# A change to a kernel

A Trainium2 kernel in raw Bass. Each change is traced through the code before it is run; then its result is given, and at the end why.

## The inputs

From the reference program:

~~~python
D_MODEL = 1024
BATCH = 1
SEQ = 512
DEPTH = 2
N_EVEN = (DEPTH + 1) // 2
N_ODD = DEPTH // 2
ALPHA = (2 * DEPTH) ** 0.25
BETA = (8 * DEPTH) ** -0.25
LN_EPS = 1e-5
SC_WIDTH = D_MODEL
SC_KERNEL = 3
SSM_INNER = D_MODEL
SSM_HEADDIM = 64
SSM_HEADS = SSM_INNER // SSM_HEADDIM
SSM_GROUPS = 2
SSM_STATE = 128
SSM_CONV = 4
SSM_CHUNK = 128
SSM_XBC = SSM_INNER + 2 * SSM_GROUPS * SSM_STATE
MIX0_IN = 3 * SC_WIDTH + SSM_INNER + SSM_XBC + SSM_HEADS
MIX0_OUT = SC_WIDTH + SSM_INNER
FOX_HEADS = 16
FOX_HEADDIM = D_MODEL // FOX_HEADS
FOX_WIDTH = FOX_HEADS * FOX_HEADDIM
FOX_IN = 3 * FOX_WIDTH + FOX_HEADS
FOX_BLOCK = 128
D_FF = 2816
FFN_KERNEL = 3
N_MIXERS = 2
N_ATTN_LAYERS = (DEPTH + N_MIXERS - 1) // N_MIXERS
N_GMLP_LAYERS = DEPTH // N_MIXERS
HEAD_DIM = 64
N_HEADS = D_MODEL // HEAD_DIM
N_KV_HEADS = N_HEADS // 4
KV_GROUP = N_HEADS // N_KV_HEADS
Q_WIDTH = N_HEADS * HEAD_DIM
KV_WIDTH = N_KV_HEADS * HEAD_DIM
QKV_WIDTH = Q_WIDTH + 2 * KV_WIDTH
GRID_W = 64
def setup_inputs(seed=0):
    out = dict(first_inputs(seed))
    for name, value in second_inputs(seed + 1).items():
        if name != "x":
            out[name + "_2"] = value
    return out
def setup_inputs(seed=0):
    import zlib
    import numpy as np
    out = dict(_drawn_inputs(seed))
    spreads = {}
    factors = {'ssm_conv_b': 8.0,
     'ssm_d': 3.624,
     'ssm_norm_g': 8.0,
     'ffn_conv_b': 8.0,
     'norm1_g_2': 3.237,
     'attn_q_norm_g_2': 8.0,
     'attn_k_norm_g_2': 8.0,
     'gmlp_b_in_2': 8.0,
     'gmlp_ln_g_2': 5.559,
     'gmlp_ln_b_2': 44.852,
     'gmlp_b_s_2': 5.918}
    for name, (base, spread) in spreads.items():
        noise = np.random.default_rng([zlib.crc32(name.encode()), seed]).standard_normal(out[name].shape)
        drawn = base * np.exp(spread * noise) if base else spread * noise
        out[name] = __import__('jax').numpy.asarray(drawn.astype(out[name].dtype))
    for name, factor in factors.items():
        out[name] = (out[name] * factor).astype(out[name].dtype)
    return out
~~~

## The kernel

This version passes the check below. Parts that the changes do not touch are left out, as marked.

~~~python
from contextlib import ExitStack
import numpy as np
import concourse.bass as bass
from concourse import mybir
F32 = mybir.dt.float32
F32R = mybir.dt.float32r
ALU = mybir.AluOpType
ACT = mybir.ActivationFunctionType
AX = mybir.AxisListType
P = 128
T = 512
NT = T // P
D = 1024
KD = D // P
# ... lines 15 to 20 left out
HD = 64
# ... lines 22 to 36 left out
QT = (0, 2, 3, 1)
# ... lines 38 to 65 left out
SMALL_AFTER, FORGET_AFTER, CUM_AFTER = 3, 8, 11
# ... lines 67 to 72 left out
def host_constants():
# ... lines 74 to 88 left out
    onehot = np.zeros((P, 16), np.float32)
# ... lines 90 to 95 left out
def build_in(ctx, nc, a, out):
# ... lines 97 to 102 left out
    def at(name, shape, offset, dt=F32):
        return nc.alloc_sbuf_tensor_at(name, shape, dt, offset=offset)
    def take(name, shape, dt=F32):
        words = int(np.prod(shape[1:]))
        t = at(name, shape, cursor[0], dt)
        cursor[0] += (4 * words + 31) // 32 * 32
        assert cursor[0] <= base + 4 * slab_words, (name, cursor[0] - base - 4 * slab_words)
        return t
# ... lines 111 to 114 left out
    xhi = take("xhi", [P, KD, T], F32R)
    xlo = take("xlo", [P, KD, T], F32R)
    act_at = cursor[0]
    ahi = take("ahi", [P, 2, 2, T], F32R)
    alo = take("alo", [P, 2, 2, T], F32R)
    xres = take("xres", [P, NT, D])
    arena_at = cursor[0]
    ARENA = 86 * KB
    take("arena", [P, ARENA])
    def arena(name, shape, kb):
        assert kb * KB + int(np.prod(shape[1:])) <= ARENA, name
        return at(name, shape, arena_at + 1024 * kb)
    def scratch(name, shape, kb, dt=F32):
        assert kb * KB + int(np.prod(shape[1:])) <= 32 * KB, name
        return at(name, shape, xt_at + 1024 * kb, dt)
    def actmem(name, shape, kb):
        assert kb * KB + int(np.prod(shape[1:])) <= 16 * KB, name
        return at(name, shape, act_at + 1024 * kb)
    consts = take("consts", [P, 4, P])
    ident, tri, ones, cmask = (consts[:, i] for i in range(4))
    NTAB = 6
    tab = take("tab", [P, NTAB * P])
# ... lines 137 to 142 stand in the diff
    nscale = take("nscale", [P, 4, KD])
    stats = take("stats", [P, NT, 6, 6])
    mv = take("mv", [P, NT, 2])
    sumsq = take("sumsq", [P, NT, 2])
    std = take("std", [P, NT])
    rstd = take("rstd", [P, NT])
    std2 = take("std2", [P, NT])
    rstd2 = take("rstd2", [P, NT])
    eps_ln = take("eps_ln", [P, 2])
    warm = take("warm", [P, 8])
    rowst = take("rowst", [P, 3, 64])
    ps = ctx.enter_context(nc.psum_tensor("ps", [P, 8, 512], F32))
# ... lines 155 to 163 left out
    hb = actmem("hb", [P, 2, T], 0)
    pb = actmem("pb", [P, 2, T], 4)
    narrow = actmem("narrow", [P, T], 8)
    sm = actmem("sm", [P, 16, NT, 16], 12)
    gbuf = scratch("gbuf", [P, 16, P], 0)
    mbuf = scratch("mbuf", [P, 16, P], 8)
    xdt = [scratch("xdt0", [P, D], 16), actmem("xdt1", [P, D], 0)]
    xdd = [scratch("xdd0", [P, D], 20), actmem("xdd1", [P, D], 4)]
# ... lines 172 to 177 left out
    gb = actmem("gb", [P, 2, D], 0)
# ... lines 179 to 181 left out
    hid_ff = arena("hid_ff", [P, NFF, T], 0)
    gt = arena("gt", [P, 2, T], 44)
    ut = arena("ut", [P, 2, T], 48)
    gs = arena("gs", [P, 2, T], 52)
    acc = arena("acc", [P, 48, P], 56)
# ... lines 187 to 196 stand in the diff
    rinv_t = scratch("rinv_t", [P, T], 18)
    rdup = at("rdup", [P, NT, P], arena_at + 1024 * 84)
    pbuf = scratch("pbuf", [P, PSLOTS, T], 20)
    ptb1 = actmem("ptb1", [P, TSLOTS, T], 0)
    qT = arena("qT", [P, 8, T], 0)
# ... lines 202 to 210 left out
    sqb = actmem("sqb", [P, NT, T], 0)
    qn = actmem("qn", [P, T], 8)
    ra = actmem("ra", [P, T], 10)
    rb = actmem("rb", [P, T], 12)
    hsum = actmem("hsum", [P, 3, NT, 8], 14)
# ... lines 216 to 229 left out
    def sem(name):
        return ctx.enter_context(nc.semaphore(name))
    raw_in = [sem(f"raw_in{i}") for i in range(RING)]
    w_hi, w_lo = sem("w_hi"), sem("w_lo")
    unit_done = sem("unit_done")
    tile_done = sem("tile_done")
    a_hi, a_lo = sem("a_hi"), sem("a_lo")
    consts_in, small_in = sem("consts_in"), sem("small_in")
    ident_in, xa_in, xb_in = sem("ident_in"), sem("xa_in"), sem("xb_in")
    tab_zero, tab_in, tab_tp, tab_ready = sem("tab_zero"), sem("tab_in"), sem("tab_tp"), sem("tab_ready")
    prep = sem("prep")
    wf_hi, wf_lo, f_mm = sem("wf_hi"), sem("wf_lo"), sem("f_mm")
    narrow_mm, narrow_ev = sem("narrow_mm"), sem("narrow_ev")
    res_add, gated = sem("res_add"), sem("gated")
    stat_done, aggr_done, sq_done, std_done, rstd_done = (
        sem("stat_done"), sem("aggr_done"), sem("sq_done"), sem("std_done"), sem("rstd_done"))
    nrm_done, xt_tp, xt_ev, xt_hi, xt_lo = (
        sem("nrm_done"), sem("xt_tp"), sem("xt_ev"), sem("xt_hi"), sem("xt_lo"))
    gb_in, res_mul, res_done = sem("gb_in"), sem("res_mul"), sem("res_done")
    half_sq, rms_std, rms_rstd = sem("half_sq"), sem("rms_std"), sem("rms_rstd")
    xbc_aff, xbc_conv, xbc_silu = sem("xbc_aff"), sem("xbc_conv"), sem("xbc_silu")
    sc_h, sc_step, scb_done, z_done = sem("sc_h"), sem("sc_step"), sem("scb_done"), sem("z_done")
    dts, dta = sem("dt_dve"), sem("dt_act")
    tok_tp, tok_ev_a, tok_ev_d = sem("tok_tp"), sem("tok_ev_act"), sem("tok_ev_dve")
    cums_mm, ssd_off, ssd_g, ssd_r, ssd_d, ssd_e, ssd_cbm, ssd_m, ssd_x, ssd_mm, ssd_y, ssd_prev = (
        sem(n) for n in ("cums_mm", "ssd_off", "ssd_g", "ssd_r", "ssd_d", "ssd_e", "ssd_cbm", "ssd_m", "ssd_x", "ssd_mm",
                         "ssd_y", "ssd_prev"))
    gt_u, gt_sq, gt_std, gt_r, gt_n, gt_tp, gt_ev = (
        sem(n) for n in ("gate_u", "gate_sq", "gate_std", "gate_r", "gate_n", "gate_tp", "gate_ev"))
    ff_act, ff_dve = sem("ff_act"), sem("ff_dve")
# ... lines 260 to 266 stand in the diff
    at_rc, at_rv = sem("at_recip_copied"), sem("at_recip_value")
    q_sq, q_sum, q_std, q_step, v_ev, q1_copied, q1_sq, q1_step, bd_tp, bd_ev_a, bd_ev_d, qkg_in, q_tab = (
        sem(n) for n in ("q_sq", "q_sum", "q_std", "q_step", "v_ev", "q1_copied", "q1_sq", "q1_step", "build_tp",
                         "build_ev_act", "build_ev_dve", "qkg_in", "q_tab"))
    gate_out, gate_in = sem("gate_out"), sem("gate_in")
    relu_done, mlp_done = sem("relu_done"), sem("mlp_done")
    gu_ev, bb_in0, bb_in1, gv_add, gv_gelu, gv_stat, gv_aggr, gv_std, gv_rstd, gv_nrm = (
        sem(n) for n in ("gu_ev", "bb_in0", "bb_in1", "gv_add", "gv_gelu", "gv_stat", "gv_aggr", "gv_std",
                         "gv_rstd", "gv_nrm"))
    bb_in = [bb_in0, bb_in1]
    ws_in, bs_in, ws_tp, ws_ev, rs_mm, rs_ev, gm_mm, gm_k, gm_z, gm_uv = (
        sem(n) for n in ("ws_in", "bs_in", "ws_tp", "ws_ev", "rs_mm", "rs_ev", "gm_mm", "gm_k", "gm_z", "gm_uv"))
    out_in = sem("out_in")
# ... lines 280 to 354 left out
    def sp_load(sp, start, e, j, src, dst):
# ... lines 356 to 361 left out
        sp.dma_start(dst, src).then_inc(raw_in[s], 16)
    def sp_params(sp):
# ... lines 364 to 366 left out
        for i, name in enumerate(("ssm_dt_bias", "ssm_a_log", "ssm_d", "fox_b_f")):
            sp.dma_start(small[:, i], a[name].to_broadcast([P, 16])).then_inc(small_in, 16)
# ... lines 369 to 408 left out
    def _(sp):
# ... lines 410 to 439 left out
        sp.wait_ge(res_add, 60)
        sp.dma_start(y_out[:, :, 0:HALF], xres[:, :, 0:HALF]).then_inc(out_in, 16)
        for t in range(NT):
            sp.wait_ge(res_add, 60 + t + 1)
# ... lines 444 to 446 left out
    def _(pool):
        def lo_part(u, j):
            pool.wait_ge(w_hi, u + 1)
            pool.tensor_tensor(wlo[:, j], raw[:, j], whi[:, j].bitcast(F32), ALU.subtract).then_inc(w_lo, 1)
# ... lines 451 to 490 left out
    def act_whi(act, start, e, j):
# ... lines 492 to 499 left out
        act.activation(whi[:, s], raw[:, s], ACT.Copy).then_inc(w_hi, 1)
    AHEAD = 3
    def bank_f(j):
        return 4 + j % 4
    def act_params(act):
        load_x(act, 2, 0, xa_in)
        load_x(act, 2, 1, xb_in)
        act.dma_start(onehot[:], a["onehot"]).then_inc(consts_in, 16)
    TAB_LOADS = 16 * len(loads)
    def act_table(act):
        act.wait_ge(consts_in, 32)
        act.wait_ge(tab_tp, 1)
        act.activation(tab[:, 0:4 * P], ps[:, 0, :], ACT.Copy).then_inc(tab_ready, 1)
        act.wait_ge(tab_tp, 2)
        act.activation(tab[:, 4 * P:6 * P], ps[:, 1, 0:2 * P], ACT.Copy).then_inc(tab_ready, 1)
        act.wait_ge(small_in, 16 * 5)
        act.activation(wf_hi_t[:], wf_raw[:], ACT.Copy).then_inc(wf_hi, 1)
        act.wait_ge(tab_ready, 2)
    def act_xt(act, q, scale, bias):
        for k in range(KD):
# ... lines 520 to 522 left out
            act.activation(xf[:, k % 2], ps[:, k % 4], ACT.Identity, scale=scale(k), bias=bias(k)).then_inc(xt_ev, 1)
    def act_xbc(act):
        S = U0["xbc"]
# ... lines 526 to 533 left out
        def silu(e, j):
            act.wait_ge(xbc_conv, e * 3 + 3)
            dst = xbcT[:, e:e + 1] if isinstance(e, int) else xbcT[:, bass.ds(e, 1)]
            act.activation(dst, cv0[:, j % 2:j % 2 + 1], ACT.Silu).then_inc(xbc_silu, 1)
# ... lines 538 to 546 left out
    def act_narrow(act, q):
        act.wait_ge(narrow_mm, q + 1)
        act.activation(narrow[0:16], ps[0:16, 1], ACT.Copy).then_inc(narrow_ev, 1)
    def act_soft_exp(act, s_dve, s_act):
        act.wait_ge(s_dve, 3)
        act.activation(sm[:, 3], sm[:, 2], ACT.Exp, scale=-1.0).then_inc(s_act, 1)
    def act_soft_log(act, s_dve, s_act):
        act.wait_ge(s_dve, 4)
        act.activation(sm[:, 7], sm[:, 4], ACT.Ln).then_inc(s_act, 1)
    def act_scp(act):
        S = U0["scp"]
        with act.Fori(0, 4) as i:
            for j in range(RING):
                act_whi(act, S + AHEAD, i * RING + j, j)
                if j % 2:
                    act.wait_ge(unit_done, i * RING + (S + j + 1))
                    act.wait_ge(sc_step, i * 8 + (4 * (j // 2) + 1))
                    act.activation(hb[:, j // 2], ps[:, bank_f(j)], ACT.Copy).then_inc(sc_h, 1)
    def act_plain(act, name):
        S, n = U0[name], NUNITS[name]
        run(act, n, lambda e, j: act_whi(act, S + AHEAD, e, j))
    def act_z(act):
        S = U0["z"]
# ... lines 570 to 577 left out
    def act_ssd(act):
        for g in range(0, 12, 2):
            t, r = divmod(g, 3)
            act.wait_ge(tok_tp, g + 1)
            if r < 2:
                act.activation(xs_tok[:, t, r * HALF:(r + 1) * HALF], ps[:, g % 4], ACT.Copy).then_inc(tok_ev_a, 1)
            else:
                act.activation(b_tok[:, t], ps[:, g % 4, 0:256], ACT.Copy).then_inc(tok_ev_a, 1)
        act.wait_ge(dts, 15)
        act.activation(sm[:, 12], sm[:, 15], ACT.Exp).then_inc(dta, 1)
        act.activation(sm[:, 13], sm[:, 11], ACT.Exp).then_inc(dta, 1)
        act.activation(sm[:, 14], ps[:, 1, 64:128].rearrange("p (c h) -> p c h", c=NT), ACT.Exp).then_inc(dta, 1)
# ... lines 590 to 602 left out
    def act_out0_head(act, split, step):
# ... lines 604 to 608 left out
        act.activation(mv[:], sumsq[:], ACT.Sqrt, scale=1.0 / HALF, bias=eps_ln[:, 0:1]).then_inc(gt_std, 1)
        step(2, 2, 0, 0)
        step(3, 3, 0, 0)
        for k in range(KD):
            act.wait_ge(gt_tp, k + 1)
            act.activation(ya_yb[:, 8 + k], ps[:, 4 + k % 4], ACT.Copy, scale=col("normg", k)).then_inc(gt_ev, 1)
        act.wait_ge(gt_ev, 8)
    def act_first_splits(act, src):
        for m in range(2):
            act.activation(ahi[:, m], src[:, 2 * m:2 * m + 2], ACT.Copy).then_inc(a_hi, 1)
    def act_jit(act, name, src, after_h0=None, last=False, head=None):
        H, S, A = PAIRS[name], U0[name], A0[name]
        def split(m0, e, j, k0):
            k = k0 + e
            x = src[:, 2 * k:2 * k + 2] if isinstance(k, int) else src[:, bass.ds(e * 2 + 2 * k0, 2)]
            act.activation(ahi[:, (m0 + j) % 2], x, ACT.Copy).then_inc(a_hi, 1)
# ... lines 625 to 629 left out
        first = 2
        if head:
            head(act, split, step)
            first = 4
# ... lines 634 to 650 left out
    def load_gb(act, dst, g_ap, b_ap):
        act.dma_start(dst[:, 0], g_ap.to_broadcast([P, D])).then_inc(gb_in, 16)
        act.dma_start(dst[:, 1], b_ap.to_broadcast([P, D])).then_inc(gb_in, 16)
    def act_ln_std(act, r, t):
        act.wait_ge(aggr_done, NT * r + t + 1)
        act.activation(std[:, t:t + 1], mv[:, t, 1:2], ACT.Sqrt, bias=eps_ln[:, 0:1]).then_inc(std_done, 1)
# ... lines 657 to 664 left out
    def act_ffn(act, L):
        S, FA, FD = U0[f"up{L}"], 66 * L, 110 * L
        for lo, hi, ada in FFN_PARTS:
            if lo == 10:
                act_first_splits(act, hid_ff)
            with act.Fori(lo, hi) as i:
                for b in range(2):
# ... lines 672 to 674 left out
                    act.activation(gt[:, b], ps[:, bank_f(2 * b)], ACT.Identity, scale=col(f"cw{L}_2g", pr),
                                   bias=col(f"cb{L}g", pr)).then_inc(ff_act, 1)
                    if ada:
                        for s in range(2):
                            if lo == 0:
                                act.wait_ge(xt_lo, KD * (2 * L + 2))
                            if lo or b:
# ... lines 682 to 685 left out
                    if lo:
                        act.wait_ge(ff_dve, i * 10 + (FD + 5 * b - 5))
                    act.activation(ut[:, b], ps[:, bank_f(2 * b + 1)], ACT.Identity, scale=col(f"cw{L}_2u", pr),
                                   bias=col(f"cb{L}u", pr)).then_inc(ff_act, 1)
                    act.wait_ge(ff_dve, i * 10 + (FD + 5 * b + 2))
                    act.activation(gs[:, b], gt[:, b], ACT.Silu).then_inc(ff_act, 1)
# ... lines 692 to 703 stand in the diff
                act_soft_exp(act, fl_dve, fl_act)
            if e == FORGET_AFTER + 1:
                act_soft_log(act, fl_dve, fl_act)
    def act_attn(act, A, ptb, causal, hook=None, build=None):
        B, G = 64 * A, 32 * A
        def p_out(w):
            if w < 0:
                return
            N = (QT[w % 4] + 1) * P if causal else T
# ... lines 713 to 716 left out
            act.activation(ptb[:, z, 0:N], ps[:, TBANK, 0:N], ACT.Copy).then_inc(at_pt_a, 1)
        for g in range(32 + LAG):
# ... lines 719 to 721 left out
            if g < 32:
                N = (QT[g % 4] + 1) * P if causal else T
# ... lines 724 to 738 left out
    def act_rms_std(act, s, t, scale, bias):
        act.activation(std2[:, t:t + 1], sumsq[:, t, 1:2], ACT.Sqrt, scale=scale, bias=bias).then_inc(rms_std, 1)
    def act_rms_tail(act, s, r, name, early):
# ... lines 742 to 744 left out
        for t in range(NT):
            if t == 2 and early:
                act_next_whi(act, name, 2)
            act.wait_ge(res_add, 8 * r + 4 + t + 1)
# ... lines 749 to 752 left out
    def act_double_tail(act, r, name):
# ... lines 754 to 760 left out
        def norm(t, h):
            c = slice(h * HALF, (h + 1) * HALF)
            act.wait_ge(rms_rstd, t + 1)
            act.activation(nrm[:, t, c], xres[:, t, c], ACT.Copy, scale=rstd2[:, t:t + 1]).then_inc(nrm_done, 1)
# ... lines 765 to 780 left out
    def act_qkv(act):
        S = U0["qkv"]
        act.dma_start(cs[:], a["cs"].rearrange("(t p) a d -> p t a d", p=P)).then_inc(qkg_in, 16)
        act.dma_start(qkg[:, 0], a["attn_q_norm_g_2"].to_broadcast([P, HD])).then_inc(qkg_in, 16)
        act.dma_start(qkg[:, 1], a["attn_k_norm_g_2"].to_broadcast([P, HD])).then_inc(qkg_in, 16)
        for e in range(13):
            if e < 12:
                act_whi(act, S + AHEAD, e, e % 4)
            if e in (4, 8):
# ... lines 790 to 796 left out
                if hh == 0:
                    for t in range(NT):
                        act.activation(v2[:, t], ps[:, b0 + t, 256:512], ACT.Copy).then_inc(v_ev, 1)
                act.wait_ge(q_sum, 5 * hh + 4)
                act.activation(hsum[:, 1, :, 0:nh], hsum[:, 0, :, 0:nh], ACT.Sqrt, scale=1.0 / HD,
                               bias=eps_ln[:, 1:2]).then_inc(q_std, 1)
        for j in range(K_BUILDS):
            act.wait_ge(bd_tp, j + 1)
            act.activation(kT[:, j], ps[:, j], ACT.Copy).then_inc(bd_ev_a, 1)
        act.wait_ge(unit_done, END["qkv"])
        for t in range(NT):
            act.activation(q1raw[:, t], ps[:, 4 + t], ACT.Copy).then_inc(q1_copied, 1)
    def act_q1_std(act):
        act.wait_ge(q_sum, 14)
        act.activation(hsum[:, 1], hsum[:, 0], ACT.Sqrt, scale=1.0 / HD, bias=eps_ln[:, 1:2]).then_inc(q_std, 1)
    def act_build_at(act, g):
        p = g // 4 + 1
        if g % 4 == 0 and Q_FIRST <= p < 8:
            act.wait_ge(bd_tp, K_BUILDS + p + 1)
            act.activation(qT[:, p], ps[:, RBANK], ACT.Copy, scale=HD ** -0.5).then_inc(bd_ev_a, 1)
    def act_gate(act, s):
        act.wait_ge(gate_out, 64)
        act.dma_start(gate[:], gate_rows[s:s + 1].to_broadcast([P, D])).then_inc(gate_in, 16)
    def act_mlp(act, L):
        S = U0[f"mu{L}"]
        def unit(e, j):
# ... lines 823 to 827 left out
            act.activation(relu[:, j % 2], ps[:, bank_f(j)], ACT.Relu).then_inc(relu_done, 1)
# ... lines 829 to 836 left out
    def act_gv(act):
        S = U0["gv"]
# ... lines 839 to 848 left out
        for e in range(25):
            if e < 24:
                act_whi(act, S + AHEAD, e, e % 4)
            if e == 2:
                for b in range(4):
                    act.wait_ge(ws_tp, b + 1)
                    act.activation(wsT[:, 4 * b:4 * b + 4], ps[:, b], ACT.Copy).then_inc(ws_ev, 1)
            if e == 3:
                for b in range(4):
                    act.wait_ge(rs_mm, b + 1)
                    act.activation(rs_b[:, 4 * b:4 * b + 4], ps[:, b], ACT.Copy).then_inc(rs_ev, 1)
# ... lines 860 to 868 left out
        act.activation(std[:], mv[:, :, 1], ACT.Sqrt, bias=eps_ln[:, 1:2]).then_inc(gv_std, 1)
    def act_gu(act):
        S = U0["gu"]
        for e in range(NGM):
# ... lines 873 to 876 left out
            act.activation(ug[:, e % GU_SLOTS], ps[:, bank_f(e)], ACT.Gelu, bias=col("gbin", e)).then_inc(gu_ev, 1)
# ... lines 878 to 904 left out
    def _(act):
# ... lines 906 to 915 left out
        act.activation(sm[:, 8, 0], small[:, 1], ACT.Exp).then_inc(dta, 1)
# ... lines 917 to 929 left out
        act.activation(wf_hi_t[:], wf_raw[:], ACT.Copy).then_inc(wf_hi, 1)
        act_fox_qk(act)
        act_plain(act, "fv")
        act.wait_ge(unit_done, END["fv"])
        act.activation(ident_r[:], ident, ACT.Copy).then_inc(mask_ready, 1)
        act.activation(cmask_r[:], cmask, ACT.Copy).then_inc(mask_ready, 1)
# ... lines 936 to 948 left out
        def beside(g):
            if g == 4:
                act_q1_std(act)
            if g == 28:
                act.wait_ge(at_o, 12)
                act_first_splits(act, oT2)
        act_attn(act, 1, ptb2, False, hook=beside, build=lambda g: act_build_at(act, g))
        for s, (name, src) in enumerate((("o", oT2), ("md0", hid_mlp), ("go", vg), ("md1", hid_mlp))):
# ... lines 957 to 964 left out
            def squares(h, r=r, s=s):
                act_square(act, s + 1, h, lambda t: act.wait_ge(res_add, 8 * r + 4 * h + t + 1))
# ... lines 967 to 976 left out
    def dve_x_first(dve):
        for k in range(KD):
# ... lines 979 to 981 left out
            dve.tensor_tensor(xlo[:, k], ps[:, k % 4], xhi[:, k].bitcast(F32), ALU.subtract).then_inc(xt_lo, 1)
    def dve_xt(dve, q, resid=None):
        for k in range(KD):
# ... lines 985 to 987 left out
            dve.tensor_tensor(xlo[:, k], xf[:, k % 2], xhi[:, k].bitcast(F32), ALU.subtract).then_inc(xt_lo, 1)
            if resid is not None:
                dve_resid(dve, resid, k)
    def dve_xbc(dve):
        with dve.Fori(0, 3) as i:
            for j in range(4):
                c, src = cv0[:, j % 2], ps[:, bank_f(j)]
                dve.wait_ge(xbc_aff, i * 4 + (j + 1))
                for k in range(3):
                    d = k + 1
                    if k:
# ... lines 999 to 1005 stand in the diff
            n[0] += 1
            dve.wait_ge(s_dve, n[0])
        dve.wait_ge(f_mm, base_mm)
        step(dve.tensor_tensor(sm[:, 0], ps[:, 0, 0:64].rearrange("p (c h) -> p c h", c=NT),
# ... lines 1010 to 1021 stand in the diff
        step(dve.tensor_tensor(sm[:, 7], sm[:, 7], sm[:, 3], ALU.mult))
        if positive:
            step(dve.scalar_tensor_tensor(dst, sm[:, 0], 0.0, sm[:, 7], ALU.max, ALU.add))
        else:
            step(dve.scalar_tensor_tensor(dst, sm[:, 0], 0.0, sm[:, 7], ALU.min, ALU.subtract))
        return n[0]
    def dve_scp(dve):
        with dve.Fori(0, 4) as i:
            for b in range(2):
# ... lines 1031 to 1033 left out
                dve.tensor_tensor(p, ps[:, bank_f(2 * b):bank_f(2 * b) + 1], hb[:, b:b + 1], ALU.mult).then_inc(sc_step, 1)
# ... lines 1035 to 1042 left out
    def dve_scb(dve):
        S = U0["scb"]
        dve.wait_ge(sc_step, 33)
        def unit(e, j):
            dve.wait_ge(unit_done, e + (S + 1))
            y = ya_yb[:, bass.ds(e, 1)]
            dve.tensor_tensor(y, ps[:, bank_f(j):bank_f(j) + 1], y, ALU.mult).then_inc(scb_done, 1)
# ... lines 1050 to 1054 left out
    def dve_ssd(dve):
# ... lines 1056 to 1063 left out
        dve.tensor_copy(sm[:, 11], ps[:, 1, 0:64].rearrange("p (c h) -> p c h", c=NT)).then_inc(dts, 1)
# ... lines 1065 to 1072 left out
        def inputs(c):
            dve.tensor_tensor(gbuf[:], tri.unsqueeze(1).to_broadcast([P, 16, P]),
                              sm[:, 10, c].unsqueeze(2).to_broadcast([P, 16, P]), ALU.mult).then_inc(ssd_g, 1)
# ... lines 1076 to 1078 left out
            dve.tensor_tensor(heads(xdt[c % 2][:]), heads(xs_tok[:, c]), bc_h(sm[:, 9, c]), ALU.mult).then_inc(ssd_x, 1)
# ... lines 1080 to 1082 left out
            dve.tensor_tensor(heads(xdd[c % 2][:]), heads(xdt[c % 2][:]), bc_h(sm[:, 12, c]), ALU.mult).then_inc(ssd_x, 1)
        inputs(0)
        for c in range(NT):
# ... lines 1086 to 1094 left out
            dve.tensor_tensor(cbm[:], ps[:, 0, 0:256].rearrange("p (g t) -> p g t", g=2),
                              tri.unsqueeze(1).to_broadcast([P, 2, P]), ALU.mult).then_inc(ssd_cbm, 1)
# ... lines 1097 to 1102 left out
            for g in range(2):
                dve.wait_ge(ssd_e, 2 * c + g + 1)
                dve.tensor_tensor(mbuf[:, 8 * g:8 * g + 8], mbuf[:, 8 * g:8 * g + 8],
                                  cbm[:, g].unsqueeze(1).to_broadcast([P, 8, P]), ALU.mult).then_inc(ssd_m, 1)
# ... lines 1107 to 1110 left out
            else:
                ystep(dve.tensor_tensor(heads(dskip[:]), heads(xs_tok[:, c]), bc_h(small[:, 2]), ALU.mult))
                if c < NT - 1:
                    dve.tensor_tensor(heads(prev[:]), heads(prev[:]), bc_h(sm[:, 14, c]), ALU.mult).then_inc(ssd_prev, 1)
# ... lines 1115 to 1140 left out
    def dve_first_splits(dve, name, src):
        for m in range(2):
            dve.wait_ge(a_hi, A0[name] + m + 1)
            dve.tensor_tensor(alo[:, m], src[:, 2 * m:2 * m + 2], ahi[:, m].bitcast(F32), ALU.subtract).then_inc(a_lo, 1)
    def dve_jit(dve, name, src, after_h0, head=None, head_at=2, done=0):
        H, A = PAIRS[name], A0[name]
        def step(m0, k0, e, j):
# ... lines 1148 to 1150 left out
            dve.tensor_tensor(alo[:, s], x, ahi[:, s].bitcast(F32), ALU.subtract).then_inc(a_lo, 1)
        first = done
        if head:
# ... lines 1154 to 1156 left out
            first = head_at
# ... lines 1158 to 1167 left out
    def dve_ln_tile(dve, r, h, t):
        x = xres[:, t, h * HALF:(h + 1) * HALF]
        n = 8 * r + 4 * h + t + 1
        dve.scalar_tensor_tensor(x, x, ALPHA, ps[:, 4 * h + t], ALU.mult, ALU.add).then_inc(res_add, 1)
        dve.wait_ge(res_add, n)
# ... lines 1173 to 1225 left out
    def dve_resid(dve, r, k):
        def scale(t):
# ... lines 1228 to 1246 left out
    def dve_ffn(dve, L):
        FA, FD = 66 * L, 110 * L
        accf = acc[:].rearrange("p m n -> p (m n)")
        for lo, hi, ada in FFN_PARTS:
            if lo == 10:
                dve_first_splits(dve, f"dn{L}", hid_ff)
            with dve.Fori(lo, hi) as i:
                for b in range(2):
                    pr = i * 2 + b
                    for z, (x, half, w) in enumerate(((gt, 2 * b, "g"), (ut, 2 * b + 1, "u"))):
                        dve.wait_ge(ff_act, i * 6 + (FA + 3 * b + 1 + z))
                        for k in range(2):
# ... lines 1259 to 1261 left out
                            dve.scalar_tensor_tensor(x[:, b, d:], ps[:, bank_f(half), :T - d], col(f"cw{L}_{1 - k}{w}", pr),
                                                     x[:, b, d:], ALU.mult, ALU.add).then_inc(ff_dve, 1)
                    if ada:
                        for s in range(2):
# ... lines 1266 to 1268 left out
                            if lo == 0:
# ... lines 1270 to 1277 left out
                                      ).then_inc(ff_dve, 1)
    def dve_mod(dve, L):
        for b in range(12):
            dve.wait_ge(mod_tp, 12 * L + b + 1)
            dve.tensor_reduce(modc[:, L, 4 * b:4 * b + 4], ps[:, 4 + b % 4].rearrange("p (m n) -> p m n", n=P), AX.X,
                              ALU.add).then_inc(mod_sum, 1)
# ... lines 1284 to 1309 stand in the diff
            dve.wait_ge(unit_done, S + 4 * h + 4)
            for t in range(NT):
                dve.tensor_copy(vtok[:, t, h * HALF:(h + 1) * HALF], ps[:, 4 * h + t]).then_inc(fv_ev, 1)
    def dve_attn(dve, A, oT, ptb, causal, hook=None):
        B, G = 64 * A, 32 * A
        def pv_out(pr):
# ... lines 1316 to 1320 left out
        for g in range(32 + LAG):
            if hook:
                hook(g)
            if g < 32:
                N = (QT[g % 4] + 1) * P if causal else T
                dve.wait_ge(at_s, G + g + 1)
                dve.tensor_reduce(rowst[:, 0, 2 * g:2 * g + 2], ps[:, 2 * (g % 2):2 * (g % 2) + 2, 0:N], AX.X, ALU.max,
                                  negate=True).then_inc(at_max, 1)
            w = g - LAG
            if w >= 0:
                N = (QT[w % 4] + 1) * P if causal else T
# ... lines 1332 to 1335 left out
                dve.tensor_copy(ptb[:, z + 1, 0:N], ps[:, TBANK + 1, 0:N]).then_inc(at_pt_d, 1)
            if g % 4 == 1 and g > 4:
# ... lines 1338 to 1343 left out
                dve.tensor_copy(rdup[:].rearrange("p i (b d) -> p (i b) d", d=HD),
                                rowst[:, 2, 8 * pr:8 * pr + 8].unsqueeze(2).to_broadcast([P, 8, HD])).then_inc(at_rinv, 1)
# ... lines 1346 to 1348 left out
    def dve_gated_tile(dve, s, h, t):
# ... lines 1350 to 1352 left out
        dve.tensor_tensor(xres[:, t, c], part, xres[:, t, c], ALU.add).then_inc(res_add, 1)
# ... lines 1354 to 1384 left out
    def dve_qkv(dve):
# ... lines 1386 to 1388 left out
        for z in range(2):
# ... lines 1390 to 1392 left out
            for e in range(2):
                sin = lambda x: x.rearrange("p t (d e) -> p t d e", e=2)[:, :, :, e]
                dve.tensor_tensor(sin(gcs[:, z, :, 1]), sin(cs[:, :, 1]),
                                  g2[:, :, 1 - e].unsqueeze(1).to_broadcast([P, NT, HD // 2]), ALU.mult).then_inc(q_tab, 1)
# ... lines 1397 to 1452 left out
    def dve_gm(dve):
        S = U0["gv"]
# ... lines 1455 to 1470 left out
        for t in range(NT):
            v = vg_part(t, 0, NGM)
            dve.tensor_scalar(v, v, mv[:, t, 0:1], rstd[:, t:t + 1], ALU.subtract, ALU.mult).then_inc(gv_nrm, 1)
# ... lines 1474 to 1476 left out
        for cc in range(NGM):
# ... lines 1478 to 1484 left out
            dve.scalar_tensor_tensor(gz[:, b].rearrange("p (n q) -> p n q", q=P),
                                     ps[:, cc % 4].rearrange("p (n q) -> p n q", q=P), col("glng", cc),
                                     gk[:, b].unsqueeze(1).to_broadcast([P, NT, P]), ALU.mult, ALU.add).then_inc(gm_z, 1)
# ... lines 1488 to 1502 left out
    def _(dve):
# ... lines 1504 to 1508 left out
        dve.tensor_tensor(wf_lo_t[:], wf_raw[:], wf_hi_t[:].bitcast(F32), ALU.subtract).then_inc(wf_lo, 1)
        dve.wait_ge(tab_ready, 2)
        dve_xbc(dve)
        assert dve_soft(dve, dts, dta, 1, small[:, 0], True, sm[:, 9]) == 12
        dve.wait_ge(dta, 3)
        dve.scalar_tensor_tensor(sm[:, 10], sm[:, 9], -1.0, sm[:, 8, 0].unsqueeze(1).to_broadcast([P, NT, 16]),
# ... lines 1515 to 1521 left out
        dve_ln_tail(dve, 0, "out0")
        dve_xt(dve, 1, resid=0)
        dve_ffn(dve, 0)
        dve.wait_ge(ff_dve, 110)
        dve_jit(dve, "dn0", hid_ff, lambda: dve_ln_half0(dve, 1, "dn0"), head=lambda dve: dve_mod(dve, 0), head_at=4, done=2)
        dve_ln_tail(dve, 1, "dn0")
# ... lines 1528 to 1535 stand in the diff
        dve_ln_tail(dve, 2, "fo")
        dve_xt(dve, 3, resid=2)
        dve_ffn(dve, 1)
        dve.wait_ge(ff_dve, 220)
        dve_jit(dve, "dn1", hid_ff, lambda: dve_ln_half0(dve, 3, "dn1"), head=lambda dve: dve_mod(dve, 1), head_at=4, done=2)
# ... lines 1541 to 1549 left out
        def beside(g):
            if g == 3:
                dve_q1_sums(dve)
            if g == 5:
                dve_q1_rstd(dve)
            if g == 29:
                dve_first_splits(dve, "o", oT2)
# ... lines 1557 to 1588 left out
    def pe_xt_tile(pe, q, t):
        if t == 0:
            pe.wait_ge(res_add, 8 * q - 4)
# ... lines 1592 to 1615 left out
    def pe_f(pe, name, freed, q=None, first=(), after=None):
        S, n = U0[name], NUNITS[name]
# ... lines 1618 to 1678 left out
    def pe_t_unit(pe, start, e, j, bank0, lh, ll, first, blocks=None):
# ... lines 1680 to 1694 left out
    def pe_t_x(pe, name, halves, free):
        S = U0[name]
        for h in range(halves):
            for s, v in free(h):
                pe.wait_ge(s, v)
            for j in range(4):
                pe_t_unit(pe, S + 4 * h, j, j, 4 * (h % 2), xhi[:, 2 * j:2 * j + 2], xlo[:, 2 * j:2 * j + 2], j == 0)
    def pe_t_tail(pe, u0, a_pair, bank0, q):
# ... lines 1703 to 1719 left out
        if q:
            for t in range(0 if q == 4 else 1, NT):
                pe_xt_tile(pe, q, t)
                if t == 1:
                    pe.wait_ge(res_add, 8 * q - 3)
                pe_busy(pe, KEEP_BUSY[t])
    def pe_t_jit(pe, name, free, head=None, q=None):
        H, S, A = PAIRS[name], U0[name], A0[name]
# ... lines 1728 to 1821 left out
    def pe_cum(pe):
        pe.wait_ge(fl_dve, 12)
# ... lines 1824 to 1828 left out
    def pe_attn(pe, A, ptb, causal, scores, v_of, build=None):
# ... lines 1830 to 1852 left out
        for g in range(32 + LAG + 1):
# ... lines 1854 to 1858 left out
            if 0 <= w < 32:
                pe.wait_ge(at_exp, B + 2 * w + 2)
                for b in range(2):
                    if w:
                        pe.wait_ge(at_pt_d if b else at_pt_a, G + w)
                    for c in range(QT[w % 4] + 1 if causal else NT):
                        ins = pe.transpose(ps[:, TBANK + b, c * P:(c + 1) * P],
                                           pbuf[:, (2 * w + b) % PSLOTS, c * P:(c + 1) * P], ident)
                    ins.then_inc(at_tp, 1)
            if w >= 1:
                weigh(w - 1)
                if w % 4 == 0:
                    spread(w // 4 - 1)
# ... lines 1872 to 1882 stand in the diff
        p, i = divmod(g, 4)
        if g == 1:
            pe.wait_ge(bd_ev_d, Q_FIRST)
        if g == LAG:
            pe.wait_ge(q1_copied, 4)
# ... lines 1888 to 1890 left out
        for c in range(2):
            for b in range(2):
                r, n = slice(64 * b, 64 * b + 64), slice(256 * c, 256 * c + 256)
# ... lines 1894 to 1896 left out
    def pe_qkv(pe):
        S = U0["qkv"]
# ... lines 1899 to 1902 left out
        pe.wait_ge(res_add, 32)
# ... lines 1904 to 1945 left out
    def pe_gm(pe):
        S, SU = U0["gv"], U0["gu"]
# ... lines 1948 to 1959 left out
        pe.wait_ge(res_add, 48)
# ... lines 1961 to 1985 left out
        for e in range(NGM):
# ... lines 1987 to 1992 left out
            for k in range(KD):
                ins = mm3(pe, ps[:, bank_f(e)], wh[:, k], wl[:, k], xhi[:, k], xlo[:, k], k == 0, k == KD - 1)
# ... lines 1995 to 1998 left out
    def _(pe):
        pe_xt_first(pe)
        pe_f(pe, "xbc", lambda i, j: (xbc_conv, i * 12 + (3 * j - 9)), q=0)
# ... lines 2002 to 2004 left out
        pe_f(pe, "scp", lambda i, j: (sc_step, i * 8 + (1 + 4 * (j // 2) - 8 + 1)), first=((xbc_conv, 36),))
        pe_f(pe, "scb", lambda i, j: (scb_done, 4 * i + j - 3), first=((sc_step, 33 - 3),))
        pe_t_x(pe, "z", 2, lambda h: ((dts, 1),) if h == 0 else ((scb_done, 8),))
        pe_ssd(pe)
        pe_t_jit(pe, "out0", q=1, free=lambda h: ((ssd_y, 14),) if h == 0 else ((gt_ev, 8),), head=pe_gate_tp)
# ... lines 2010 to 2018 stand in the diff
        pe_attn(pe, 0, ptb1, True, scores_fox, lambda h, c: vtok[:, c, h * HD:(h + 1) * HD])
        pe_t_jit(pe, "fo", q=3, free=lambda h: ((at_exp, 64),) if h == 0 else ((at_pt_a, 32), (at_pt_d, 32), (at_o, 8)))
        pe_f(pe, "up1", lambda i, j: (ff_dve, i * 10 + (110 + 5 * (j // 2) - 10 + 2 + 2 * (j % 2))), q=3,
             first=((res_add, 24),))
        pe_t_jit(pe, "dn1", q=4, free=lambda h: ((xt_ev, 24),) if h == 0 else ((mod_done, 2),),
# ... lines 2024 to 2028 left out
        pe_f(pe, "mu0", lambda i, j: (mlp_done, i * 4 + (j - 3)), q=5, first=((res_add, 40),))
# ... lines 2030 to 2032 left out
        pe_f(pe, "mu1", lambda i, j: (mlp_done, i * 4 + (j + 29)), q=7, first=((res_add, 56),))
        pe_t_jit(pe, "md1", free=lambda h: ((xt_ev, 56),) if h == 0 else ((mlp_done, 64),))
def kernel(**inputs):
# ... lines 2036 to 2038 left out
    consts, cs, onehot = host_constants()
# ... lines 2040 to 2048 left out
~~~

## The check

Each version is built for the chip and then run in the instruction-level simulator with its race detector on. The run must end, and the outputs must be finite and agree with the reference within bounds. A version can fail by a data race, a semaphore race, a deadlock, NaN or inf, wrong values, a read of memory that it has not written, or a refusal by the build. The simulator fills memory that was never written with NaN and refuses most reads of bytes that still belong to an earlier tile. The race detector takes semaphore waits and drains, with what follows from them, as order. Queue order serves between TensorE's matmuls and transposes, except in the row-tile case below; on another engine it does not order a compute instruction's write after an earlier compute instruction's read, whatever the distance. It also counts as data races, when nothing orders them, two engines on one PSUM bank and 32-partition quadrant, reads included; two matmuls from different row tiles of one tiling mode into one bank and quadrant; and two Pool instructions in which different Q7 cores both read or both write the same 16 partitions, the cores being counted from each operand's start partition. A wait on an engine's compute instruction covers its earlier compute instructions. Most reads of SBUF or PSUM bytes last written under another tensor's name are refused, padding included.

## Change 1, to the kernel above

~~~diff
--- before.py
+++ after.py
@@ -137,6 +137,7 @@
     wf_hi_t = take("wf_hi_t", [P, KD, 16], F32R)
     wf_lo_t = take("wf_lo_t", [P, KD, 16], F32R)
     onehot = take("onehot", [P, 16])
+    hot = take("hot", [P, 16], F32R)
     small = take("small", [P, 4, 16])
     modc = take("modc", [P, 2, 48])
     ccol = take("ccol", [P, KD])
@@ -187,10 +188,10 @@
     gb3 = arena("gb3", [P, 2, D], 44)
     ADA_N = 6 * D // 4
     adaraw = [actmem("adaraw0", [P, ADA_N], 8), arena("adaraw1", [P, ADA_N], 80)]
-    qh = arena("qh", [P, 16, T], 0)
-    kh = arena("kh", [P, 16, T], 32)
+    qk_at = lambda name, kb: at(name, [P, KD, T], arena_at + 1024 * kb, F32R)
+    qhi, qlo, khi, klo = qk_at("qhi", 0), qk_at("qlo", 16), qk_at("khi", 32), qk_at("klo", 48)
     vtok = arena("vtok", [P, NT, D], 64)
-    cumx = actmem("cumx", [P, T], 10)
+    cumx = at("cumx", [P, T], arena_at + 1024 * 80, F32R)
     ident_r = scratch("ident_r", [P, P], 16, F32R)
     cmask_r = scratch("cmask_r", [P, P], 17, F32R)
     oT1 = scratch("oT1", [P, KD, T], 0)
@@ -260,7 +261,7 @@
     ada_in = [sem("ada_in0"), sem("ada_in1")]
     ada_acc, mod_tp, mod_sum, mod_done = sem("ada_acc"), sem("mod_tp"), sem("mod_sum"), sem("mod_done")
     fl_dve, fl_act, cum_mm, aug = sem("fl_dve"), sem("fl_act"), sem("cum_mm"), sem("aug")
-    fqk_ev, fv_ev, mask_ready = sem("fqk_ev"), sem("fv_ev"), sem("mask_ready")
+    fqk_hi, fqk_lo, fv_ev, mask_ready = sem("fqk_hi"), sem("fqk_lo"), sem("fv_ev"), sem("mask_ready")
     at_s, at_max, at_exp, at_rinv, at_tp, at_pt_a, at_pt_d, at_pv, at_r, at_o = (
         sem(n) for n in ("at_scores", "at_max", "at_exp", "at_rinv", "at_tp", "at_pt_act", "at_pt_dve", "at_pv",
                          "at_recip", "at_o"))
@@ -692,12 +693,10 @@
     def act_fox_qk(act):
         S = U0["fqk"]
         for e in range(16):
-            dst, scale = (qh, HD ** -0.5) if e < 8 else (kh, 1.0)
+            dst, scale = (qhi, HD ** -0.5) if e < 8 else (khi, 1.0)
             act_whi(act, S + AHEAD, e, e % RING)
             act.wait_ge(unit_done, S + e + 1)
-            for b in range(2):
-                r, h = slice(64 * b, 64 * b + 64), 2 * (e % 8) + b
-                act.activation(dst[r, h:h + 1], ps[r, bank_f(e):bank_f(e) + 1], ACT.Copy, scale=scale).then_inc(fqk_ev, 1)
+            act.activation(dst[:, e % 8], ps[:, bank_f(e)], ACT.Copy, scale=scale).then_inc(fqk_hi, 1)
             if e == SMALL_AFTER:
                 act_narrow(act, 1)
             if e == FORGET_AFTER:
@@ -999,7 +998,7 @@
                         dve.wait_ge(xbc_conv, i * 12 + (3 * j + k))
                     dve.scalar_tensor_tensor(c[:, d:], src[:, :T - d], col("ssmw", i * 4 + (12 * (2 - k) + j)), c[:, d:],
                                              ALU.mult, ALU.add).then_inc(xbc_conv, 1)
-    def dve_soft(dve, s_dve, s_act, base_mm, bias, positive, dst):
+    def dve_soft(dve, s_dve, s_act, base_mm, bias, positive, dst, beside=None):
         n = [0]
         def step(ins):
             ins.then_inc(s_dve, 1)
@@ -1010,12 +1009,16 @@
                                bias.unsqueeze(1).to_broadcast([P, NT, 16]), ALU.add))
         step(dve.tensor_scalar(sm[:, 1], sm[:, 0], -1.0, None, ALU.mult))
         step(dve.tensor_tensor(sm[:, 2], sm[:, 0], sm[:, 1], ALU.max))
+        if beside:
+            beside(0)
         dve.wait_ge(s_act, 1)
         step(dve.tensor_scalar(sm[:, 4], sm[:, 3], 1.0, None, ALU.add))
         step(dve.tensor_scalar(sm[:, 5], sm[:, 4], -1.0, None, ALU.add))
         step(dve.tensor_scalar(sm[:, 6], sm[:, 5], 0.0, None, ALU.is_equal))
         step(dve.tensor_tensor(sm[:, 5], sm[:, 5], sm[:, 6], ALU.add))
         step(dve.reciprocal(sm[:, 5], sm[:, 5]))
+        if beside:
+            beside(1)
         dve.wait_ge(s_act, 2)
         step(dve.tensor_tensor(sm[:, 7], sm[:, 7], sm[:, 6], ALU.add))
         step(dve.tensor_tensor(sm[:, 7], sm[:, 7], sm[:, 5], ALU.mult))
@@ -1284,26 +1287,25 @@
         dve.wait_ge(mod_sum, 12 * (L + 1))
         dve.tensor_tensor(modc[:, L], modc[:, L], tab[:, TAB["adab"] + 48 * L:TAB["adab"] + 48 * L + 48], ALU.add
                           ).then_inc(mod_done, 1)
+    def dve_fox_lo(dve, e):
+        hi, lo, scale = (qhi, qlo, HD ** -0.5) if e < 8 else (khi, klo, 1.0)
+        dve.wait_ge(fqk_hi, e + 1)
+        dve.scalar_tensor_tensor(lo[:, e % 8], ps[:, bank_f(e)], scale, hi[:, e % 8].bitcast(F32), ALU.mult, ALU.subtract
+                                 ).then_inc(fqk_lo, 1)
+    def dve_fox_hot(dve):
+        dve.memset(cumx[:].bitcast(F32), 0.0).then_inc(aug, 1)
+        dve.tensor_copy(hot[:], onehot[:]).then_inc(aug, 1)
     def dve_fox_aug(dve):
-        for x in (qh, kh):
-            for par, r in ((0, 64), (1, 0)):
-                dve.memset(x[r:r + 64, par::2], 0.0).then_inc(aug, 1)
-        dve.wait_ge(fl_dve, 12)
         dve.wait_ge(cum_mm, 1)
+        dve.wait_ge(aug, 2)
         cum = ps[0:16, 1]
-        for r in range(0, P, 32):
-            dve.tensor_scalar(cumx[r:r + 16], cum, 1.0 if r % 64 else -1.0, None, ALU.mult).then_inc(aug, 1)
-        dve.wait_ge(aug, 8)
-        for par, r in ((0, 64), (1, 0)):
-            def rows16(x, r0):
-                return x[r0:r0 + 16, par::2]
-            hot = lambda r0: onehot[r0:r0 + 16, par::2].unsqueeze(2).to_broadcast([16, 8, T])
-            cumb = lambda r0: cumx[r0:r0 + 16].unsqueeze(1).to_broadcast([16, 8, T])
-            dve.tensor_copy(rows16(kh, r), cumb(r)).then_inc(aug, 1)
-            dve.memset(rows16(kh, r + 32), 1.0).then_inc(aug, 1)
-            dve.tensor_copy(rows16(qh, r), hot(r)).then_inc(aug, 1)
-            dve.tensor_tensor(rows16(qh, r + 32), cumb(r + 32), hot(r + 32), ALU.mult).then_inc(aug, 1)
-    AUG = 16
+        for r in (0, 64):
+            dve.tensor_scalar(cumx[r:r + 16], cum, -1.0, None, ALU.mult).then_inc(aug, 1)
+        dve.wait_ge(aug, 4)
+        for r in (0, 64):
+            dve.scalar_tensor_tensor(cumx[r + 32:r + 48], cum, -1.0, cumx[r:r + 16].bitcast(F32), ALU.mult, ALU.subtract
+                                     ).then_inc(aug, 1)
+    AUG = 6
     def dve_fv(dve):
         S = U0["fv"]
         for h in range(2):
@@ -1528,8 +1530,16 @@
         dve_xt(dve, 2, resid=1)
         dve.wait_ge(wf_hi, 2)
         dve.tensor_tensor(wf_lo_t[:], wf_raw[:], wf_hi_t[:].bitcast(F32), ALU.subtract).then_inc(wf_lo, 1)
-        assert dve_soft(dve, fl_dve, fl_act, 2, small[:, 3], False, sm[:, 9]) == 12
+        dve_fox_hot(dve)
+        for e in range(FORGET_AFTER):
+            dve_fox_lo(dve, e)
+        assert dve_soft(dve, fl_dve, fl_act, 2, small[:, 3], False, sm[:, 9],
+                        beside=lambda n: dve_fox_lo(dve, FORGET_AFTER + n)) == 12
+        for e in range(FORGET_AFTER + 2, CUM_AFTER + 1):
+            dve_fox_lo(dve, e)
         dve_fox_aug(dve)
+        for e in range(CUM_AFTER + 1, 16):
+            dve_fox_lo(dve, e)
         dve_fv(dve)
         dve_attn(dve, 0, oT1, ptb1, True)
         dve_jit(dve, "fo", oT1, lambda: dve_ln_half0(dve, 2, "fo"))
@@ -1872,11 +1882,15 @@
             if build:
                 build(g)
     def scores_fox(pe, g):
-        i = QT[g % 4]
-        N = (i + 1) * P
-        for b in range(2):
-            h, bank = 2 * (g // 4) + b, 2 * (g % 2) + b
-            pe.matmul(ps[:, bank, 0:N], qh[:, h, i * P:N], kh[:, h, 0:N], start=True, stop=False)
+        p, i = g // 4, QT[g % 4]
+        N, q = (i + 1) * P, slice(i * P, (i + 1) * P)
+        halves = tuple((slice(64 * b, 64 * b + 64), 2 * (g % 2) + b) for b in range(2))
+        for l, x in ((qhi, khi), (qhi, klo), (qlo, khi)):
+            for r, bank in halves:
+                pe.matmul(ps[:, bank, 0:N], l[r, p, q], x[r, p, 0:N], start=l is qhi and x is khi, stop=False)
+        for b, (r, bank) in enumerate(halves):
+            pe.matmul(ps[:, bank, 0:N], hot[r, 2 * p + b:2 * p + b + 1].to_broadcast([64, P]), cumx[r, 0:N], start=False, stop=False)
+        for r, bank in halves:
             ins = pe.matmul(ps[:, bank, i * P:N], ident_r[:], cmask_r[:], start=False, stop=True)
         return ins
     def scores_gqa(pe, g):
@@ -2010,9 +2024,9 @@
         pe_f(pe, "up0", lambda i, j: (ff_dve, i * 10 + (5 * (j // 2) - 10 + 2 + 2 * (j % 2))), q=1, first=((res_add, 8),))
         pe_t_jit(pe, "dn0", q=2, free=lambda h: ((xt_ev, 8),) if h == 0 else ((mod_done, 1),),
                  head=lambda pe: pe_mod(pe, 0))
-        pe_f(pe, "fqk", lambda i, j: (fqk_ev, i * 8 + (2 * j - 6)), q=2, first=((res_add, 16),),
+        pe_f(pe, "fqk", lambda i, j: (fqk_lo, i * 4 + (j - 3)), q=2, first=((res_add, 16),),
              after=lambda e: pe_forget(pe, e))
-        pe_t_x(pe, "fv", 2, lambda h: ((aug, 8),) if h == 0 else ((fqk_ev, 32),))
+        pe_t_x(pe, "fv", 2, lambda h: ((aug, AUG),) if h == 0 else ((fqk_lo, 16),))
         pe.wait_ge(fv_ev, 8)
         pe.wait_ge(aug, AUG)
         pe.wait_ge(mask_ready, 2)
~~~

### Trace

1. The hunks in order:
 - New tile `hot` [P,16] F32R, 64 bytes.
 - `qh`/`kh` (arena KiB 0-32, 32-64) become `qhi, qlo, khi, klo`, 16 KiB each at 0, 16, 32, 48. `cumx` moves to arena 80-82 as F32R.
 - `fqk_ev` becomes `fqk_hi`, `fqk_lo`.
 - ACT makes one full-height copy per unit.
 - `dve_soft` gets a `beside` hook after steps 3 and 8.
 - New `dve_fox_lo`, `dve_fox_hot`, a shorter `dve_fox_aug`, AUG = 6.
 - DVE program order interleaves the lo parts.
 - `scores_fox` uses three split products, a `hot`/`cumx` product and the mask.
 - PE waits use `fqk_lo` and AUG.

2. Space. `hot` adds 64 bytes. Visible takes: xhi and xlo 32 KiB, ahi and alo 16, xres 16, arena 86, which is 150 KiB. The small tiles sum to 2048+3072+1024+64+256+384+32+128+576+32+32+128+32+32+768 = 8608 bytes. The takes for the weight ring are in omitted lines, so the total cannot be formed. Growth is two 32-byte units. Nothing printed shows an overflow.

3. Arena overlap. `vtok` is [P,4,1024], KiB 64-80; `cumx` is 80-82; `rdup` is 84-86. `adaraw1` is 1536 words, KiB 80-86, so it shares bytes with `cumx`. Does the memset race with a reader of `adaraw1`? DVE's reads in layer 0 end under `ff_dve`, and `dve.wait_ge(ff_dve, 110)` comes before `dve_jit(dve, "dn0"...)`. The DMAs that filled it were awaited before being read. The layer 1 loads follow ACT's `wait_ge(xt_lo, KD * (2 * L + 2))` = 32, set by `dve_xt(dve, 3)`, which follows attention and `fo`. Both sides are ordered on the printed lines.

4. Other overwritten tiles. `gb3` is at 44-52 and `acc` at 56-80. If the residual in `dve_xt(dve, 2)` reads `gb3`, `khi` reaches KiB 44 only at e = 14, and unit 14 needs `fqk_lo` >= 11, which DVE posts after `dve_xt`. `klo[:, 0]` at 48 is written after `fqk_hi` >= 9, which goes through `unit_done` of unit 8, itself needing `fqk_lo` >= 5. `acc` was read by PE before `mod_sum`, awaited in `dve_mod`. `hid_ff` was consumed before the `fqk` units. No gap.

5. PSUM banks in `fqk`. Unit u uses bank 4 + u%4. The freed wait is `i * 4 + (j - 3)` = u-3. Unit 4 needs 1, which is lo(0); unit 9 needs 6, lo(5); unit 15 needs 12, lo(11). Each is the previous tenant of that bank. Do ACT and DVE read one bank together? lo(e) waits `fqk_hi` >= e+1, set by ACT's read of that bank, and ACT then goes to another bank. PE's overwrite follows lo(e), hence the ACT read too. Closed.

6. Deadlock trace. DVE does lo(0)..lo(7), giving `fqk_lo` = 8, enough for units up to 11. `dve_soft` waits `f_mm` 2, whose PE position lies in omitted `pe_forget`. FORGET_AFTER = 8 fits, since unit 8 needs only 5. Steps 1-3 give `fl_dve` = 3. `beside(0)` is lo(8), needing `fqk_hi` 9; ACT issues that copy before `act_soft_exp` in iteration 8. Exp waits 3, already posted. Steps 4-8 give 8. `beside(1)` is lo(9), needing `fqk_hi` 10; ACT in iteration 9 copies first, then `act_soft_log` waits 4. Step count ends at 3+5+4 = 12, as asserted.

7. Then lo(10), lo(11) need `fqk_hi` 11 and 12; ACT needs units 10 and 11, which need `fqk_lo` 7 and 8. `pe_cum` waits `fl_dve` 12, already reached, and gives `cum_mm` for `dve_fox_aug`. Lo(12)..lo(15) follow, with PE units 12-15 needing 9..12. No cycle appears.

8. `aug` counts: memset 1, copy 2, two hi rows 4, two lo rows 6. `dve.wait_ge(aug, 2)` orders the hi writes after the memset; `wait_ge(aug, 4)` orders the reads of hi. AUG = 6 matches. `fv` half 0 waits 6, after the last read of `ps[0:16, 1]`; half 1 waits `fqk_lo` 16, which frees banks 4-7. All increments of each of these two semaphores come from one engine.

9. Operand rules. `dve_fox_lo` has one PSUM input and one SBUF input. The `cumx` low-part instruction reads PSUM at partition 0 and SBUF at 0 or 64, writing 32 or 96. The Trainium skill limits VectorE to one PSUM tensor input, and its different-quadrant hazard concerns two SBUF inputs; neither applies. `memset` through `bitcast(F32)` puts plain zeros under a tile later read as F32R; would the build object to an unrounded writer? Zero needs no rounding, and the Trainium skill does not say that such a writer is refused. This stays a residual doubt.

10. Row tiles in `scores_fox`. For g = 0: p = 0, i = 0, N = 128; b = 0 uses rows 0-63 into bank 0, b = 1 rows 64-127 into bank 1. For g = 13: p = 3, QT[1] = 2, N = 384, banks 2 and 3. For g = 31: p = 7, i = 1, N = 256, banks 2 and 3. Does one bank ever see both row tiles? Parity fixes b, so row tile 0 meets only even banks and row tile 64 only odd ones. The Trainium skill's collision is between different row tiles of one mode in one bank and quadrant. The mask matmul uses all 128 rows, another mode, and completes in order. Closed.

11. Accumulation flags. `start` is true only for `qhi`/`khi`, once per bank over columns 0:N; the others add. The mask stops the group on `i * P:N`. The increment rides on the last matmul, so `at_s` covers both banks.

12. Values. Old scores added `-cum` at the key and `+cum` at the query. The new product adds only `-cum[h, key]`, split into hi in rows r..r+15 and lo in r+32..r+47. The dropped term is constant along a row and cancels in softmax, since `at_max` takes the row maximum. Rows 16-31 and 48-63 of each half of `cumx` are zero from the memset. `hot` rows r+32 hold the one-hot too, as the old `hot(r0)` use of rows r+32 required. Column `2 * p + b` is the head. The scale 1/8 is applied alike to hi and lo. The omitted lo·lo product is tiny.

13. First writers. `qhi`/`khi` come from ACT over all 16 units, `qlo`/`klo` from DVE, `hot` from `onehot`, whose load is behind `tab_ready` and ACT's `consts_in` 32. PE waits `fv_ev` 8, covering DVE's earlier lo parts and, through them, ACT's hi parts, then AUG and `mask_ready` 2.

14. Weighing. No step leads to a failure. The riskiest new access is the two-engine read of `ps[:, bank_f(e)]`, closed by `dve.wait_ge(fqk_hi, e + 1)` and the `fqk_lo` bank wait. What remains is the build's view of the bitcast memset and of the zero-step stationary operand, and the unseen slab limit. The forecast is a pass.

Verdict before the run: it passes the check (chance of passing: 79 in 100).

### Result

The version passed the check. It also gave the right result on a Trainium2 chip.

## Why change 1 passed

A near version failed with a data race:

~~~text
RaceCondition: Single-core race (core 0)
WRITE(ptb1_126) without proper synchronization with prior op READ(cumx_119) which is PE instruction #4177, but this WRITE is only synchronized with PE instructions through #4164.
Prior Instruction I-12476 :  PE Matmult out=[dt.float32@ps_set+1024:[[4096, 128], [1, 384]]] in=[dt.float32r@cumx_119_set:[[512, 64], [1, 384]], dt.float32r@hot_117_set+128:[[1024, 64], [1, 128]]] start_tensor_calc=False stop_tensor_calc=False tile_size=(64, 128) tile_position=(0, 0) 
[cut]
~~~

From that version to this one:

~~~diff
--- before.py
+++ after.py
@@ -138,4 +138,5 @@
     wf_lo_t = take("wf_lo_t", [P, KD, 16], F32R)
     onehot = take("onehot", [P, 16])
+    hot = take("hot", [P, 16], F32R)
     small = take("small", [P, 4, 16])
     modc = take("modc", [P, 2, 48])
@@ -190,7 +191,6 @@
     qk_at = lambda name, kb: at(name, [P, KD, T], arena_at + 1024 * kb, F32R)
     qhi, qlo, khi, klo = qk_at("qhi", 0), qk_at("qlo", 16), qk_at("khi", 32), qk_at("klo", 48)
-    hot = at("hot", [P, KD, P], arena_at + 1024 * 80, F32R)
     vtok = arena("vtok", [P, NT, D], 64)
-    cumx = at("cumx", [P, T], act_at + 1024 * 10, F32R)
+    cumx = at("cumx", [P, T], arena_at + 1024 * 80, F32R)
     ident_r = scratch("ident_r", [P, P], 16, F32R)
     cmask_r = scratch("cmask_r", [P, P], 17, F32R)
@@ -1295,18 +1295,16 @@
     def dve_fox_hot(dve):
         dve.memset(cumx[:].bitcast(F32), 0.0).then_inc(aug, 1)
-        for b in range(2):
-            r = slice(64 * b, 64 * b + 64)
-            dve.tensor_copy(hot[r], onehot[r, b::2].unsqueeze(2).to_broadcast([64, KD, P])).then_inc(aug, 1)
+        dve.tensor_copy(hot[:], onehot[:]).then_inc(aug, 1)
     def dve_fox_aug(dve):
         dve.wait_ge(cum_mm, 1)
-        dve.wait_ge(aug, 3)
+        dve.wait_ge(aug, 2)
         cum = ps[0:16, 1]
         for r in (0, 64):
             dve.tensor_scalar(cumx[r:r + 16], cum, -1.0, None, ALU.mult).then_inc(aug, 1)
-        dve.wait_ge(aug, 5)
+        dve.wait_ge(aug, 4)
         for r in (0, 64):
             dve.scalar_tensor_tensor(cumx[r + 32:r + 48], cum, -1.0, cumx[r:r + 16].bitcast(F32), ALU.mult, ALU.subtract
                                      ).then_inc(aug, 1)
-    AUG = 7
+    AUG = 6
     def dve_fv(dve):
         S = U0["fv"]
@@ -1891,6 +1889,6 @@
             for r, bank in halves:
                 pe.matmul(ps[:, bank, 0:N], l[r, p, q], x[r, p, 0:N], start=l is qhi and x is khi, stop=False)
-        for r, bank in halves:
-            pe.matmul(ps[:, bank, 0:N], hot[r, p], cumx[r, 0:N], start=False, stop=False)
+        for b, (r, bank) in enumerate(halves):
+            pe.matmul(ps[:, bank, 0:N], hot[r, 2 * p + b:2 * p + b + 1].to_broadcast([64, P]), cumx[r, 0:N], start=False, stop=False)
         for r, bank in halves:
             ins = pe.matmul(ps[:, bank, i * P:N], ident_r[:], cmask_r[:], start=False, stop=True)
~~~

The easiest break was the lifetime of `cumx`. Before, only DVE read it, while building `kh` and `qh`, so its place at `actmem("cumx", [P, T], 10)` was dead before attention. Now PE reads `cumx[r, 0:N]` in every `scores_fox` call, while ACT and DVE fill `ptb1 = actmem("ptb1", [P, TSLOTS, T], 0)`. The line that keeps it right is `cumx = at("cumx", [P, T], arena_at + 1024 * 80, F32R)`: KiB 80-82, after `vtok` (64-80) and before `rdup` (84-86).

The near version had `act_at + 1024 * 10`, the bytes of `ptb1` slot 5. Its message names `WRITE(ptb1_126)` against `READ(cumx_119)`. The read I-12476 has `hot_117` at +128, so p = 1; N = 384 gives i = 2, and PSUM +1024 is bank 2. That is g = 5, b = 0, rows 0-63. The write was ordered only through PE #4164, the read is #4177. The message names no writing engine; a DVE copy into `ptb[:, z + 1, 0:N]` is likely. The rule comes from the message and the check: a write after another engine's read needs a wait that covers that read. No chip result is given for the near version.

The trace in hindsight. The forecast was right. Step 3 came nearest the deciding point: it placed `cumx` at 80-82 beside `vtok` and `rdup`. It tested only `adaraw1` for a race, and no step compared the old address with `ptb1` or noted that PE now reads `cumx` throughout attention. Step 14 named the `ps[:, bank_f(e)]` read as riskiest instead.

Step 3 rested on unprinted ada loads, steps 6 and 7 on the unprinted body of `pe_forget`. The pass settles for this build the bitcast `memset`, the zero-step `to_broadcast([64, P])` stationary operand and the slab space; the chip result was right too.

To carry over. When a scratch tile once consumed during setup becomes a matmul operand read throughout a later phase, compare its bytes with every tile other engines write in that phase.
